# Scan of the chunked WKV recurrence: full-height score matmuls over a zero-filled U half, a halved mask for the k-to-r scores, and a fixed order for the matmul groups

A Trainium2 kernel in Tile, reviewed for correctness before it was run.

## The reference

~~~python
import jax, jax.numpy as jnp
from jax import lax
import numpy as np
D_MODEL = 1024
BATCH = 1
SEQ = 512
DEPTH = 1
DEC_BATCH = 8
DEC_SEQ = 1
PAST_LEN = 4096
PAGE_SIZE = 128
HEAD_SIZE = 64
N_HEADS = D_MODEL // HEAD_SIZE
DECAY_LORA = 64
ICLR_LORA = 64
GATE_LORA = 128
CONV_WIDTH = 3
D_FF = ((8 * D_MODEL // 3 + 127) // 128) * 128
PLE_DIM = 256
SHIFT_COLS = 3 * D_MODEL + DECAY_LORA + ICLR_LORA + GATE_LORA
CONV_COLS = 3 * D_MODEL
GATE_COLS = 2 * D_MODEL
IN_COLS = SHIFT_COLS + CONV_COLS + GATE_COLS
RMS_EPS = 1e-6
GN_EPS = 64e-5
NORM_EPS = 1e-12
kernel_name = "rwkv7_shortconv_gated_hybrid_step"
def rmsnorm(x, g):
    xf = x.astype(jnp.float32)
    y = xf * lax.rsqrt(jnp.mean(xf * xf, axis=-1, keepdims=True) + RMS_EPS) * g.astype(jnp.float32)
    return y.astype(x.dtype)
def swiglu(h, w_gate, w_up, w_down):
    return (jax.nn.silu(h @ w_gate) * (h @ w_up)) @ w_down
def split_cols(z, sizes):
    idx = np.cumsum(sizes)[:-1].tolist()
    return jnp.split(z, idx, axis=-1)
def wkv_step(S, inp):
    r_t, decay_t, k_t, v_t, kk_t, b_t = inp
    sa = jnp.einsum('bhvk,bhk->bhv', S, kk_t)
    S = (S * decay_t[:, :, None, :]
         - sa[..., None] * b_t[:, :, None, :]
         + v_t[..., None] * k_t[:, :, None, :])
    y = jnp.einsum('bhvk,bhk->bhv', S, r_t)
    return S, y
def rwkv7_branch(zs, S0, w_decay_up, decay_bias, w_iclr_up, iclr_bias, w_gate_up,
                 k_k, k_a, r_k, gn_w, gn_b):
    B, T, _ = zs.shape
    r, k, v, wd, ad, gd = split_cols(zs, [D_MODEL, D_MODEL, D_MODEL, DECAY_LORA, ICLR_LORA, GATE_LORA])
    f32 = jnp.float32
    w = -jax.nn.softplus(-(decay_bias + jnp.tanh(wd) @ w_decay_up).astype(f32)) - 0.5
    decay = jnp.exp(-jnp.exp(w))
    a = jax.nn.sigmoid((iclr_bias + ad @ w_iclr_up).astype(f32))
    g = jax.nn.sigmoid(gd) @ w_gate_up
    heads = lambda t: t.astype(f32).reshape(B, T, N_HEADS, HEAD_SIZE)
    kk = heads(k * k_k)
    kk = kk / jnp.maximum(jnp.linalg.norm(kk, axis=-1, keepdims=True), NORM_EPS)
    k_mod = k.astype(f32) * (1.0 + (a - 1.0) * k_a.astype(f32))
    rh, kh, vh, ah, dh = heads(r), heads(k_mod), heads(v), heads(a), heads(decay)
    bh = kk * ah
    tm = lambda t: jnp.moveaxis(t, 1, 0)
    S_new, ys = lax.scan(wkv_step, S0.astype(f32), (tm(rh), tm(dh), tm(kh), tm(vh), tm(kk), tm(bh)))
    y = jnp.moveaxis(ys, 0, 1)
    mean = jnp.mean(y, axis=-1, keepdims=True)
    var = jnp.mean(jnp.square(y - mean), axis=-1, keepdims=True)
    y = (y - mean) * lax.rsqrt(var + GN_EPS)
    y = y.reshape(B, T, D_MODEL) * gn_w.astype(f32) + gn_b.astype(f32)
    bonus = jnp.sum(rh * kh * r_k.astype(f32), axis=-1, keepdims=True) * vh
    y = (y + bonus.reshape(B, T, D_MODEL)).astype(zs.dtype) * g
    return y, S_new
def short_conv_branch(zc, conv0, conv_w):
    gb, gc, u = split_cols(zc, [D_MODEL, D_MODEL, D_MODEL])
    T = zc.shape[1]
    cu = gc * u
    full = jnp.concatenate([conv0.astype(cu.dtype), cu], axis=1)
    y = full[:, 0:T] * conv_w[0]
    for j in range(1, CONV_WIDTH):
        y = y + full[:, j:j + T] * conv_w[j]
    return gb * y, full[:, T:]
def decoder_layer(x, p, S0, shift0, conv0,
                  norm_ffn1, w_ffn1_gate, w_ffn1_up, w_ffn1_down,
                  norm_mix, w_in, mu_shift, w_decay_up, decay_bias, w_iclr_up, iclr_bias,
                  w_gate_up, k_k, k_a, r_k, gn_w, gn_b, conv_w, w_out,
                  norm_ffn2, w_ffn2_gate, w_ffn2_up, w_ffn2_down,
                  norm_ple, w_ple_gate, w_ple_proj):
    x = x + 0.5 * swiglu(rmsnorm(x, norm_ffn1), w_ffn1_gate, w_ffn1_up, w_ffn1_down)
    h = rmsnorm(x, norm_mix)
    z = h @ w_in
    z_sh, z_conv, z_gate = split_cols(z, [SHIFT_COLS, CONV_COLS, GATE_COLS])
    z_prev = jnp.concatenate([shift0[:, None, :].astype(z_sh.dtype), z_sh[:, :-1]], axis=1)
    zs = z_sh + mu_shift * (z_prev - z_sh)
    new_shift = z_sh[:, -1]
    y_a, S_new = rwkv7_branch(zs, S0, w_decay_up, decay_bias, w_iclr_up, iclr_bias, w_gate_up,
                              k_k, k_a, r_k, gn_w, gn_b)
    y_b, conv_new = short_conv_branch(z_conv, conv0, conv_w)
    g_a, g_b = split_cols(jax.nn.sigmoid(z_gate), [D_MODEL, D_MODEL])
    x = x + (g_a * y_a + g_b * y_b) @ w_out
    x = x + 0.5 * swiglu(rmsnorm(x, norm_ffn2), w_ffn2_gate, w_ffn2_up, w_ffn2_down)
    x = x + jax.nn.sigmoid(rmsnorm(x, norm_ple) @ w_ple_gate) * (p @ w_ple_proj)
    return x, S_new, new_shift, conv_new
def setup_inputs(seed: int = 0) -> dict:
    key = jax.random.key(seed)
    ks = iter(jax.random.split(key, 48))
    f32 = jnp.float32
    nrm = lambda shape, scale: jax.random.normal(next(ks), shape, f32) * scale
    gain = lambda shape: 1.0 + 0.05 * jax.random.normal(next(ks), shape, f32)
    L, D = DEPTH, D_MODEL
    return {
        "x_prompt": nrm((BATCH, SEQ, D), 1.0),
        "x_sample": nrm((DEC_BATCH, DEC_SEQ, D), 1.0),
        "p_prompt": nrm((DEPTH, BATCH, SEQ, PLE_DIM), 1.0),
        "p_sample": nrm((DEPTH, DEC_BATCH, DEC_SEQ, PLE_DIM), 1.0),
        "state_wkv": nrm((L, DEC_BATCH, N_HEADS, HEAD_SIZE, HEAD_SIZE), 0.1),
        "state_shift": nrm((L, DEC_BATCH, SHIFT_COLS), 1.0),
        "state_conv": nrm((L, DEC_BATCH, CONV_WIDTH - 1, D), 0.5),
        "norm_ffn1": gain((L, D)),
        "w_ffn1_gate": nrm((L, D, D_FF), D ** -0.5),
        "w_ffn1_up": nrm((L, D, D_FF), D ** -0.5),
        "w_ffn1_down": nrm((L, D_FF, D), D_FF ** -0.5),
        "norm_mix": gain((L, D)),
        "w_in": nrm((L, D, IN_COLS), D ** -0.5),
        "mu_shift": jax.random.uniform(next(ks), (L, SHIFT_COLS), f32),
        "w_decay_up": nrm((L, DECAY_LORA, D), DECAY_LORA ** -0.5),
        "decay_bias": nrm((L, D), 0.5),
        "w_iclr_up": nrm((L, ICLR_LORA, D), ICLR_LORA ** -0.5),
        "iclr_bias": nrm((L, D), 0.1),
        "w_gate_up": nrm((L, GATE_LORA, D), GATE_LORA ** -0.5),
        "k_k": 0.85 + nrm((L, D), 0.05),
        "k_a": gain((L, D)),
        "r_k": nrm((L, N_HEADS, HEAD_SIZE), 0.1),
        "gn_w": gain((L, D)),
        "gn_b": nrm((L, D), 0.02),
        "conv_w": nrm((L, CONV_WIDTH, D), CONV_WIDTH ** -0.5),
        "w_out": nrm((L, D, D), D ** -0.5),
        "norm_ffn2": gain((L, D)),
        "w_ffn2_gate": nrm((L, D, D_FF), D ** -0.5),
        "w_ffn2_up": nrm((L, D, D_FF), D ** -0.5),
        "w_ffn2_down": nrm((L, D_FF, D), D_FF ** -0.5),
        "norm_ple": gain((L, D)),
        "w_ple_gate": nrm((L, D, D), D ** -0.5),
        "w_ple_proj": nrm((L, PLE_DIM, D), PLE_DIM ** -0.5),
        "norm_final": gain((D,)),
    }
def reference(x_prompt, x_sample, p_prompt, p_sample, state_wkv, state_shift, state_conv,
              norm_ffn1, w_ffn1_gate, w_ffn1_up, w_ffn1_down,
              norm_mix, w_in, mu_shift, w_decay_up, decay_bias, w_iclr_up, iclr_bias,
              w_gate_up, k_k, k_a, r_k, gn_w, gn_b, conv_w, w_out,
              norm_ffn2, w_ffn2_gate, w_ffn2_up, w_ffn2_down,
              norm_ple, w_ple_gate, w_ple_proj, norm_final):
    xp, xs = x_prompt, x_sample
    bp = x_prompt.shape[0]
    wkv_p, sh_p, cv_p, wkv_s, sh_s, cv_s = [], [], [], [], [], []
    for i in range(DEPTH):
        lw = (norm_ffn1[i], w_ffn1_gate[i], w_ffn1_up[i], w_ffn1_down[i],
              norm_mix[i], w_in[i], mu_shift[i], w_decay_up[i], decay_bias[i], w_iclr_up[i], iclr_bias[i],
              w_gate_up[i], k_k[i], k_a[i], r_k[i], gn_w[i], gn_b[i], conv_w[i], w_out[i],
              norm_ffn2[i], w_ffn2_gate[i], w_ffn2_up[i], w_ffn2_down[i],
              norm_ple[i], w_ple_gate[i], w_ple_proj[i])
        S0p = jnp.zeros((bp, N_HEADS, HEAD_SIZE, HEAD_SIZE), state_wkv.dtype)
        sh0p = jnp.zeros((bp, SHIFT_COLS), state_shift.dtype)
        cv0p = jnp.zeros((bp, CONV_WIDTH - 1, D_MODEL), state_conv.dtype)
        xp, Sp, shp, cvp = decoder_layer(xp, p_prompt[i], S0p, sh0p, cv0p, *lw)
        xs, Ss, shs, cvs = decoder_layer(xs, p_sample[i], state_wkv[i], state_shift[i], state_conv[i], *lw)
        wkv_p.append(Sp.astype(state_wkv.dtype)); sh_p.append(shp.astype(state_shift.dtype)); cv_p.append(cvp.astype(state_conv.dtype))
        wkv_s.append(Ss.astype(state_wkv.dtype)); sh_s.append(shs.astype(state_shift.dtype)); cv_s.append(cvs.astype(state_conv.dtype))
    y_prompt = rmsnorm(xp, norm_final)
    y_sample = rmsnorm(xs, norm_final)
    new_wkv_prompt = jnp.stack(wkv_p, 0)
    new_shift_prompt = jnp.stack(sh_p, 0)
    new_conv_prompt = jnp.stack(cv_p, 0)
    new_wkv_sample = jnp.stack(wkv_s, 0)
    new_shift_sample = jnp.stack(sh_s, 0)
    new_conv_sample = jnp.stack(cv_s, 0)
    return (y_prompt, y_sample, new_wkv_prompt, new_shift_prompt, new_conv_prompt, new_wkv_sample, new_shift_sample, new_conv_sample)
_drawn_inputs = setup_inputs
def setup_inputs(seed=0):
    import zlib
    import numpy as np
    out = dict(_drawn_inputs(seed))
    spreads = {}
    factors = {'k_k': 81.296, 'gn_w': 4.448, 'gn_b': 8.0, 'norm_ffn2': 3.294, 'norm_ple': 148.627}
    for name, (base, spread) in spreads.items():
        noise = np.random.default_rng([zlib.crc32(name.encode()), seed]).standard_normal(out[name].shape)
        drawn = base * np.exp(spread * noise) if base else spread * noise
        out[name] = __import__('jax').numpy.asarray(drawn.astype(out[name].dtype))
    for name, factor in factors.items():
        out[name] = (out[name] * factor).astype(out[name].dtype)
    return out
~~~

## The kernel before

This version passed the check below.

Parts that the change does not touch are left out, as marked.

~~~python
import math
import numpy as np
import concourse.bass as bass
import concourse.tile as tile
from concourse import mybir
F32 = mybir.dt.float32
F32R = mybir.dt.float32r
I32 = mybir.dt.int32
AF = mybir.ActivationFunctionType
ALU = mybir.AluOpType
AX = mybir.AxisListType
P = 128
D = 1024
NT = 8
T = 512
B = 8
N = T + B
HN = N // 2
DFF = 2816
NF = DFF // P
FH = NF // 2
H = 16
C = 32
NC = T // C
NZ = 26
KAPPA = math.exp(-0.5)
_VECS = [
# ... lines 28 to 31 left out
_VOFF = {}
# ... lines 33 to 36 left out
NV = _o
def rsqrt(eng, pool, x, y):
    a = pool.tile([P, 16], F32, tag="nwt", name="nwt", bufs=2)[:x.shape[0], :x.shape[1]]
# ... lines 40 to 45 left out
def hybrid_step(tc, I, O):
    nc = tc.nc
    from contextlib import ExitStack
    with ExitStack() as top:
        gp = top.enter_context(tc.tile_pool(name="gp", bufs=1))
        wp = top.enter_context(tc.tile_pool(name="wp", bufs=3))
        pp = top.enter_context(tc.tile_pool(name="pp", bufs=1, space=bass.MemoryType.PSUM))
        dp = top.enter_context(tc.tile_pool(name="dp", bufs=1, space=bass.MemoryType.DRAM))
        X = [gp.tile([P, N], F32, tag=f"x{m}", name=f"x{m}") for m in range(NT)]
        vec = gp.tile([P, NV], F32, name="vec")
        cst = gp.tile([P, 2, P], F32, name="cst")
# ... lines 57 to 65 left out
        def mmps(name):
            return pp.tile([P, 512], F32, tag="mm", name=name, bufs=3)
        def mwps(name):
            return pp.tile([P, 512], F32, tag="mw", name=name, bufs=2)
        turn = [0]
        def fps(name):
            tag, bufs = (("mm", 3), ("mm", 3), ("mm", 3), ("xy", 2), ("xy", 2), ("us", 1))[turn[0] % 6]
            turn[0] += 1
            return pp.tile([P, 512], F32, tag=tag, name=name, bufs=bufs)
        def wload(src, nk, pool=wp, w=8):
            raw = pool.tile([P, w, P], F32, tag="raw", name="raw", bufs=2)
            nc.sync.dma_start(raw[:, :nk, :], src)
            return raw
        def wsplit(raw, nk, lo_eng, pool=wp, w=8):
            hi = pool.tile([P, w, P], F32R, tag="hi", name="hi", bufs=2)
            lo = pool.tile([P, w, P], F32R, tag="lo", name="lo", bufs=2)
# ... lines 82 to 91 left out
        HALF = (slice(0, HN), slice(HN, N))
        ALL = slice(0, N)
        def mm(w, x, name, consume, k0=0, k_outer=False):
            nk = w[2]
            ps = [None, None]
# ... lines 97 to 103 left out
        def run(jobs, lag=2):
            nxt = jobs[0][0]()
            queue = []
            for i, (_, x, consume, flags) in enumerate(jobs):
# ... lines 108 to 110 left out
                def later(ps, cs, consume=consume, n=0 if "s" in flags else lag):
                    queue.append((consume, ps, cs))
                    while len(queue) > n:
                        f, a, b = queue.pop(0)
# ... lines 115 to 125 left out
        def pair(pool, k):
            return (pool.tile([P, N], F32R, tag=f"xh{k}", name=f"xh{k}"),
                    pool.tile([P, N], F32R, tag=f"xl{k}", name=f"xl{k}"))
        GT = 87
        GROUPS = (0, GT, HN - GT)
        class Norm:
            def __init__(self, pool, eng=nc.vector):
                self.pool, self.eng = pool, eng
                self.ss = pool.tile([P, N], F32, tag="nss", name="nss")
                self.R = pool.tile([P, N], F32, tag="nR", name="nR")
                self.rs = [None, None]
            def add(self, m, cs=ALL):
                if m == 0:
                    sq = self.ss
                elif cs.start == 0:
                    sq = self.sq = self.pool.tile([P, N], F32, tag="nsq", name="nsq", bufs=2)
# ... lines 142 to 146 left out
            def rstd(self):
                for j, cs in enumerate(HALF):
                    ps = mwps("nsum")
                    nc.tensor.matmul(ps[:, :HN], lhsT=V("one").broadcast_to([P, P]), rhs=self.ss[:, cs], start=True, stop=True)
                    nc.scalar.activation(self.R[:, cs], ps[:, :HN], AF.Sqrt, bias=V("eps", 0), scale=1.0 / D)
                    nc.vector.reciprocal(self.R[:, cs], self.R[:, cs])
                return self.R
            def sums(self, j, after=None):
                ps = mwps("nsum")
                self.rs[j] = rs = gp.tile([P, 3], F32, tag="nrs", name="nrs", bufs=2)
                for i, g in enumerate(GROUPS):
                    nc.tensor.matmul(ps[:GT, i:i + 1], lhsT=self.ss[:, j * HN + g:j * HN + g + GT],
                                     rhs=V("one"), start=True, stop=True)
                got = nc.scalar.activation(rs[:GT], ps[:GT, 0:3], AF.Sqrt, bias=V("eps", 0)[:GT], scale=1.0 / D)
                if after is not None:
                    tc.add_manual_dep(got.ins, after.ins.name, mybir.DependencyInfo(
                        mybir.DependencyClass.NoSync, mybir.DependencyReason.DATA), reason="order")
                nc.vector.reciprocal(rs[:GT], rs[:GT])
            def spread(self, j):
                ps = mwps("nR")
                for i, g in enumerate(GROUPS):
                    nc.tensor.matmul(ps[:, g:g + GT], lhsT=self.rs[j][:GT, i:i + 1].broadcast_to([GT, P]),
                                     rhs=ident[:GT, :GT], start=True, stop=True)
                nc.scalar.activation(self.R[:, HALF[j]], ps[:, :HN], AF.Identity)
        def ffn(fp, wg, wu, wd, XS, R, htile, post):
# ... lines 172 to 174 left out
            def on_g(ps, cs):
                if not rr:
                    rr.append(R())
                if cs.start == 0:
                    keep["t"] = fp.tile([P, N], F32, tag="t1", name="t1", bufs=2)
                t1 = keep["t"]
                nc.vector.tensor_tensor(t1[:, cs], ps, rr[0][:, cs], ALU.mult)
                if cs.start:
                    keep["s"] = s = fp.tile([P, N], F32, tag="s", name="s", bufs=2)
                    nc.scalar.activation(s, t1, AF.Silu)
            for half in range(2):
                hs = []
                def on_u(ps, cs, hs=hs):
                    if cs.start == 0:
                        keep["u"] = fp.tile([P, N], F32, tag="u1", name="u1", bufs=2)
                    u1 = keep["u"]
                    nc.vector.tensor_tensor(u1[:, cs], ps, rr[0][:, cs], ALU.mult)
                    if cs.start:
# ... lines 193 to 195 left out
                        nc.gpsimd.tensor_tensor(hl, u1, hh[:].bitcast(F32), ALU.subtract)
                        hs.append((hh, hl))
                def on_d(ps, cs, m, half=half):
                    nc.vector.scalar_tensor_tensor(X[m][:, cs], ps, 0.5, X[m][:, cs], ALU.mult, ALU.add)
# ... lines 200 to 203 left out
                for f in range(half * FH, (half + 1) * FH):
                    jobs.append((prep(wg[f], NT), XS, on_g, ""))
                    jobs.append((prep(wu[f], NT), XS, on_u, "s" if f % FH == FH - 1 else ""))
                for m in range(NT):
                    jobs.append((prep(wd[m][:, half * FH:(half + 1) * FH, :], FH), hs,
                                 lambda ps, cs, m=m, f=on_d: f(ps, cs, m), "s" if m == NT - 1 else ""))
            return jobs
        ppd = dp.tile([NT, P, N], F32, name="ppd")
        with tc.tile_pool(name="f1", bufs=1) as fp:
            def h1(i):
                return (fp.tile([P, N], F32R, tag="hh", name="hh", bufs=13),
                        fp.tile([P, N], F32R, tag="hl", name="hl", bufs=13))
            warm = fp.tile([P, 1], F32, name="warm")
            nc.gpsimd.memset(warm, 0.0)
            nc.scalar.activation(warm, warm, AF.Identity)
            raw = fp.tile([P, FH, P], F32, tag="raw", name="raw", bufs=2)
            hi = fp.tile([P, FH, P], F32R, tag="hi", name="hi", bufs=2)
            lo = fp.tile([P, FH, P], F32R, tag="lo", name="lo", bufs=2)
# ... lines 222 to 227 left out
            XS = [pair(gp, m) for m in range(NT)]
            split(XS, 0, X[0], ALL, nc.vector, V("g_ffn1", 0))
            for m in range(1, NT):
                if m < 3:
                    ks = (slice(0, 2), slice(2, NT))[m - 1]
                    nc.scalar.activation(hi[:, ks], raw[:, ks], AF.Identity)
                    nc.vector.tensor_tensor(lo[:, ks], raw[:, ks], hi[:, ks].bitcast(F32), ALU.subtract)
# ... lines 235 to 248 left out
            for k in range(2):
                t = fp.tile([P, N], F32, tag="u1", name="pt", bufs=2)
                nc.sync.dma_start(t, I["pT"][k])
                px.append(h1(0))
                split(px, k, t, ALL, nc.gpsimd)
            def ple_proj():
                for m in range(NT):
                    w = (pw[m // 4][0], pw[m // 4][1], 2)
                    t = fp.tile([P, N], F32, tag="po", name="po", bufs=2)
# ... lines 258 to 266 left out
            def filler(n):
                for _ in range(n):
                    next(fill, None)
            HS = [pair(gp, m) for m in range(NT)]
            nrm2.sums(0)
# ... lines 272 to 276 left out
            for j, cs in enumerate(HALF):
                for m in range(NT):
                    t = fp.tile([P, HN], F32, tag="hx", name="hx", bufs=3)
# ... lines 280 to 283 left out
                    filler(1 - j)
                low0.append(fps("low"))
                for m in range(NT):
                    mm3(low0[j], lw, m, m, HS, cs, m == 0, m == NT - 1)
                filler(4)
        xd = dp.tile([NT, P, N], F32, name="xd")
        YM = []
        for m in range(NT):
            nc.sync.dma_start(xd[m], X[m])
            YM.append(gp.tile([P, N], F32, tag=f"x{m}", name=f"ym{m}"))
        with tc.tile_pool(name="mx", bufs=1) as mp:
            YS = []
            def ysplit(m):
                YS.append(pair(gp, m))
                split(YS, m, YM[m], ALL, nc.vector)
                X[m] = gp.tile([P, N], F32, tag=f"x{m}", name=f"x{m}")
                nc.sync.dma_start(X[m], xd[m])
            def wo_part():
                w = [wprep(I["wo"][m], NT, nc.vector) for m in range(2)]
                ps = [[mmps("wo"), mmps("wo")], [mmps("wo"), pp.tile([P, 512], F32, tag="xy", name="wo", bufs=2)]]
                for k in range(NT):
# ... lines 305 to 308 left out
                    yield 1.3, 0.0
                out.append(ps)
            out = []
            mix(tc, nc, mp, pp, dp, low0, wprep, mwps, mmps, V, VV, I, O, HS, YM, ysplit, wo_part,
                ident, pmask)
        with tc.tile_pool(name="f2", bufs=1) as fp:
            def h2(i):
                if i < NT:
                    return (gp.tile([P, N], F32R, tag=f"xh{i}", name="hh"),
                            gp.tile([P, N], F32R, tag=f"xl{i}", name="hl"))
                return (fp.tile([P, N], F32R, tag="hh", name="hh", bufs=4),
                        fp.tile([P, N], F32R, tag="hl", name="hl", bufs=4))
# ... lines 321 to 329 left out
            def post(m, cs):
                if cs.start == 0:
                    XS2.append(pair(fp, m))
                split(XS2, m, X[m], cs, nc.vector, V("g_ple", m))
                nrm2.add(m, cs)
# ... lines 335 to 337 left out
            def on_p(ps, cs, m):
                if not rr:
                    rr.append(nrm2.rstd())
                if cs.start == 0:
                    keep["t"] = fp.tile([P, N], F32, tag="t1", name="t1", bufs=2)
                    keep["s"] = fp.tile([P, N], F32, tag="s", name="s", bufs=2)
                    keep["q"] = fp.tile([P, N], F32, tag="u1", name="pq", bufs=2)
# ... lines 345 to 364 left out
            o = fp.tile([P, NT, N], F32, name="fo")
            POOL = (1, 3, 5)
# ... lines 367 to 375 left out
                        nc.gpsimd.tensor_tensor(o[:, m, cs], o[:, m, cs], nrm3.R[:, cs], ALU.mult)
                    else:
                        nc.vector.scalar_tensor_tensor(o[:, m, cs], X[m][:, cs], V("g_fin", m), nrm3.R[:, cs],
                                                       ALU.mult, ALU.mult)
                    if m % 2:
                        nc.sync.dma_start(O["y"][m - 1:m + 1, :, cs].rearrange("m p n -> p m n"), o[:, m - 1:m + 1, cs])
def mix(tc, nc, mp, pp, dp, low0, wprep, mwps, mmps, V, VV, I, O, HS, YM, ysplit, wo_part, ident, pmask):
    hh, hl = [a for a, _ in HS], [b for _, b in HS]
    v1, act, pool = nc.vector, nc.scalar, nc.gpsimd
    sft = mp.tile([P, NZ, B], F32, name="sft")
    cst8 = mp.tile([P, NT, 2, B], F32, tag="a", name="cst8")
    smask = mp.tile([P, T], F32, name="smask")
    nc.sync.dma_start(sft, I["sft"])
    nc.sync.dma_start(cst8, I["cv0"])
    nc.sync.dma_start(smask, I["smask"])
    nsh = mp.tile([P, NZ, B + 1], F32, name="nsh")
    omm = mp.tile([P, NZ], F32, name="omm")
    hka = mp.tile([P, 4, NT], F32, name="hka")
    v1.tensor_scalar(omm, VV("mu"), -1.0, 1.0, ALU.mult, ALU.add)
    v1.tensor_scalar(hka[:, 0, :], VV("k_a"), 0.5, None, ALU.mult)
    v1.tensor_scalar(hka[:, 1, :], VV("k_a"), -0.5, 1.0, ALU.mult, ALU.add)
    v1.tensor_scalar(hka[:, 2, :], VV("db"), 0.5, None, ALU.mult)
    v1.tensor_scalar(hka[:, 3, :], VV("ib"), 0.5, None, ALU.mult)
    v1.tensor_tensor(sft, sft, VV("mu").unsqueeze(2).broadcast_to([P, NZ, B]), ALU.mult)
    csum = mp.tile([P, NT, B], F32, name="csum")
    ctmp = mp.tile([P, NT, B], F32, tag="sg", name="ctmp")
    v1.tensor_tensor(csum, cst8[:, :, 0, :], VV("cw0").unsqueeze(2).broadcast_to([P, NT, B]), ALU.mult)
    v1.tensor_tensor(ctmp, cst8[:, :, 1, :], VV("cw1").unsqueeze(2).broadcast_to([P, NT, B]), ALU.mult)
    v1.tensor_tensor(csum, csum, ctmp, ALU.add)
    ncv = mp.tile([P, NT, 2 + 2 * B], F32, name="ncv")
    v1.tensor_copy(ncv[:, :, 2:2 + B], cst8[:, :, 1, :])
    smp = mp.tile([P, 6, NT, B], F32, name="smp")
    bonS = mp.tile([P, NT, B], F32, name="bonS")
    gS = mp.tile([P, NT, B], F32, name="gS")
    HP = (slice(0, 64), slice(64, 128))
    HALF = (slice(0, HN), slice(HN, N))
    def tt(name, bufs=1, w=N):
        return mp.tile([P, w], F32, tag=name, name=name, bufs=bufs)
    def wide(name, shape, bufs=2):
        return mp.tile([P] + shape, F32, tag=name, name=name, bufs=bufs)
# ... lines 416 to 419 left out
    def product(src, consume):
        if src is None:
            for j, cs in enumerate(HALF):
                consume(j, low0[j][:, :HN], cs)
# ... lines 424 to 426 left out
        for j, cs in enumerate(HALF):
            ps = mmps("big")
            for k in range(nk):
                nc.tensor.matmul(ps[:, :HN], lhsT=hi[:, k, :], rhs=hh[k][:, cs], start=k == 0, stop=False)
                nc.tensor.matmul(ps[:, :HN], lhsT=hi[:, k, :], rhs=hl[k][:, cs], start=False, stop=False)
                nc.tensor.matmul(ps[:, :HN], lhsT=lo[:, k, :], rhs=hh[k][:, cs], start=False, stop=k == nk - 1)
                if k == nk - 1:
                    consume(j, ps[:, :HN], cs)
                yield 0.333, 0.0
    def zshift(i, z):
        sh = tt("mp", 1, N + 1)
        pool.memset(sh[:, 0:1], 0.0)
        def consume(j, ps, cs):
# ... lines 440 to 443 left out
            v1.scalar_tensor_tensor(z[:, cs], ps, omm[:, i:i + 1], sh[:, cs], ALU.mult, ALU.add)
        return product(None if i == 24 else I["win"][i], consume)
    zz, done = {}, {}
    def rkv(p):
# ... lines 448 to 452 left out
    lora = [mp.tile([P, N], F32R, name=f"lora{i}") for i in range(2)]
    sgd = [mp.tile([P, N], F32R, name=f"sgd{i}") for i in range(2)]
# ... lines 455 to 466 left out
    def conv(p):
# ... lines 468 to 488 left out
        def on_g(j, ps, cs):
# ... lines 490 to 494 left out
            else:
                v1.scalar_tensor_tensor(y[:, cs], th[:, cs], 1.0, y[:, cs], ALU.add, ALU.mult)
                ts = slice(cs.start, min(cs.stop, T))
                pool.tensor_tensor(YM[p][:, ts], YM[p][:, ts], y[:, ts], ALU.add)
                if j == 1:
# ... lines 500 to 502 left out
    def gate(p):
        th = tt("gt")
        def on_g(j, ps, cs):
            act.activation(th[:, cs], ps, AF.Tanh, scale=0.5)
            ts = slice(cs.start, min(cs.stop, T))
            if j == 0:
                first.setdefault(p, "gate")
# ... lines 510 to 516 left out
        yield from product(I["win"][50 + p], on_g)
    mid, both = {}, {}
    st_out = {}
    GT = 104
    GROUPS = (slice(0, 4 * GT), slice(4 * GT, N))
# ... lines 522 to 525 left out
    def t2(name, w=N, tags=(None, None)):
        return [mp.tile([P, w], F32R, tag=t or name + x, name=name + x) for x, t in zip("hl", tags)]
    def small(w, x, cs, name, rows=slice(0, P)):
        ps = mwps(name)
        terms = [(w[0], x[0]), (w[0], x[1])] + [(y, x[0]) for y in w[1:]]
        for i, (a, b) in enumerate(terms):
            nc.tensor.matmul(ps[:, :HN], lhsT=a[rows], rhs=b[rows, cs], start=i == 0, stop=i == len(terms) - 1)
        return ps[:, :HN]
    blkr = mp.tile([P, P], F32R, name="blkr")
# ... lines 535 to 543 left out
    def stage(p):
# ... lines 545 to 548 left out
        for cs in HALF:
            ps, ps2 = (small(wdi, lora, cs, x, rows) for x, rows in zip(("dec", "icl"), HP))
            act.activation(sg[:, cs], ps, AF.Tanh, bias=hka[:, 2, p:p + 1], scale=0.5)
            act.activation(a[:, cs], ps2, AF.Tanh, bias=hka[:, 3, p:p + 1], scale=0.5)
# ... lines 553 to 558 left out
        eL = mp.tile([P, NC, C + 1], F32, tag="eL", name="eL")
        BK = mp.tile([P, NC, 2, C], F32, tag="BK", name="BK")
# ... lines 561 to 567 left out
        pool.tensor_tensor(km, km, k, ALU.mult)
        ps = mwps("kn")
        for i in range(5):
            nc.tensor.matmul(ps[:GT, 2 * i:2 * i + 2], lhsT=kn[:, i * GT:i * GT + GT], rhs=heads, start=True, stop=True)
        rs = mp.tile([P, 10], F32, tag="rs", name="rs", bufs=2)
        yield 0.5, 0.5
        rx = mp.tile([P, 10], F32, tag="rx", name="rx", bufs=2)
        v1.tensor_scalar(rx[:GT], ps[:GT, 0:10], 1e-24, None, ALU.max)
        rsqrt(v1, mp, rx[:GT], rs[:GT])
        yield 0.0, 2.0
        if p > 3:
            yield ("fin", p - 4) if p % 2 else ("gate", p - 3)
        yield ("r", p)
        if p % 2 == 0:
            both[p // 2] = [wide(n, [NC, 2, 64]) for n in ("AR", "UV")]
        ar, uv = both[p // 2]
        AR, UV = ar[:, :, p % 2, :].rearrange("p c (s t) -> p c s t", s=2), uv[:, :, p % 2, :]
        W = wide("W", [NC, 128], 4)
        lam = mp.tile([P, NC], F32, tag="lam", name="lam", bufs=4)
        v1.tensor_copy(lam, eL[:, :, C])
        v1.tensor_tensor(AR[:, :, 1, :], c3(r[:, :T]), eL[:, :, 1:], ALU.mult)
        kk = kn
        kps = [mwps("kn") for _ in GROUPS]
        for cs, ps in zip(GROUPS, kps):
            for g in range(cs.start, cs.stop, GT):
                i = g // GT
                for h, hp in enumerate(HP):
                    nc.tensor.matmul(ps[hp, g - cs.start:g - cs.start + GT], rhs=ident[:GT, :GT], start=True, stop=True,
                                     lhsT=rs[:GT, 2 * i + h:2 * i + h + 1].broadcast_to([GT, 64]))
        for cs, ps in zip(GROUPS, kps):
            v1.scalar_tensor_tensor(kk[:, cs], k[:, cs], V("k_k", p), ps[:, :cs.stop - cs.start], ALU.mult, ALU.mult)
        yield 1.0, 1.0
        v1.scalar_tensor_tensor(AR[:, :, 0, :], c3(kk[:, :T]), -1.0, eL[:, :, 0:C], ALU.mult, ALU.mult)
        yield 0.0, 1.5
        v1.scalar_tensor_tensor(a, a, 1.0, kk, ALU.add, ALU.mult)
# ... lines 603 to 606 left out
        sps = [mwps("sc") for _ in range(2)]
        for c0, ps in zip(range(0, NC, 8), sps):
            for c in range(c0, c0 + 8):
                o = (c - c0) * 64
                for hp in HP:
                    nc.tensor.matmul(ps[hp, o:o + 64], lhsT=fl(BK[hp, c]), rhs=ar[hp, c, p % 2, :], start=True, stop=True)
        for c0, ps in zip(range(0, NC, 8), sps):
            v1.tensor_tensor(W[:, c0:c0 + 8, 0:64], ps.rearrange("p (c x) -> p c x", x=64),
                             pmask[:, 0:64].unsqueeze(1).broadcast_to([P, 8, 64]), ALU.mult)
        yield 2.8, 1.2
        dm = dp.tile([2, NC, C, CH], F32, tag="dm", name="dm", bufs=2)
# ... lines 618 to 620 left out
        for s in range(2):
            pool.tensor_tensor(BK[:, :, s, :], BK[:, :, s, :], eL[:, :, C:C + 1].broadcast_to([P, NC, C]), ALU.mult)
        yield ("v", p)
        for i, src in ((0, r), (2, km), (3, vv), (4, kk)):
            pool.tensor_copy(smp[:, i, p, :], src[:, T:])
        v1.tensor_scalar(smp[:, 5, p, :], a[:, T:], 0.5, None, ALU.mult)
        rk = tt("sg")
        v1.scalar_tensor_tensor(rk, r, V("r_k", p), km, ALU.mult, ALU.mult)
# ... lines 629 to 634 left out
        pool.tensor_copy(bonS[:, p, :], bon[:, T:])
        v3 = c3(vv[:, :T])
        for h in range(2):
            for x in range(2):
                src = slice(64 * h + C * x, 64 * h + C * x + C)
                v1.transpose(UV[64 * h + C:64 * h + 64, :, C * x:C * x + C], v3[src])
                yield 0.0, 0.6
                for i in range(2):
                    v1.transpose(W[64 * h + C * i:64 * h + C * i + C, :, 64 + C * x:64 + C * x + C], BK[src, :, i, :])
                    yield 0.0, 0.6
        mid[p] = (W, lam, bon, dm)
    F4 = mp.tile([P, 8, C], F32, name="F4")
    Nz = mp.tile([P, NC, C], F32, name="Nz")
    pool.memset(F4, 0.0)
    pool.memset(Nz, 0.0)
    CH = C // 2
    UP = (slice(0, C), slice(64, 64 + C))
    def view(x, off, *dims):
        return bass.AP(x.tensor, x.offset + off, [x.ap[0]] + [list(d) for d in dims])
    def invert(p):
        W, lam, bon, dm = mid.pop(p)
        df = dp.tile([2, NC, C, C], F32, tag="df", name="df", bufs=2)
        Mr = mp.tile([P, C, CH], F32, tag="Mr", name="Mr")
        for g in range(4):
            nc.sync.dma_start(Mr[32 * g:32 * g + 32], dm.rearrange("h c j t -> (h c) j t"))
        for h in range(2):
            nc.sync.dma_start(Nz[64 * h:64 * h + CH, :, CH:], W[64 * h:64 * h + CH, :, CH:C])
        yield 0.0, 3.0
        ft = mp.tile([P, 2, 4, CH], F32, tag="ft", name="ft")
        FB, MB = 4 * C + CH, CH * CH
        for g in range(4):
            gsl = slice(32 * g, 32 * g + 32)
            v1.tensor_copy(view(F4[gsl], 0, (FB, 2), (C, 4), (1, CH)), view(Mr[gsl], g, (MB, 2), (4, 4), (CH, CH)))
        yield 0.0, 1.0
# ... lines 669 to 678 left out
        for g in range(4):
            nc.sync.dma_start(df.rearrange("h c (q g) t -> g (h c) q t", g=4)[g], F4[32 * g:32 * g + 32])
        for h, up in enumerate(UP):
            nc.sync.dma_start(W[up, :, 0:C], df[h].rearrange("c j t -> j c t"))
        yield 0.0, 6.0
        banks = []
        for c0 in range(0, NC, 8):
            ps = mwps("ft")
            for i in range(4):
                for odd in range(2):
                    for up in UP:
                        c = c0 + 2 * i + odd
                        qd = slice(up.start + C * odd, up.stop + C * odd)
                        nc.tensor.matmul(ps[qd, i * 128:i * 128 + 96], lhsT=W[up, c, 0:C], rhs=W[up, c, C:],
                                         start=i == 0, stop=False, skip_group_check=True)
                        nc.tensor.matmul(ps[qd, i * 128 + 96:(i + 1) * 128], lhsT=Nz[up, c, :], rhs=W[up, c, 0:C],
                                         start=False, stop=False, skip_group_check=True)
            banks.append(ps)
        yield 2.0, 0.8
        for c0, ps in zip(range(0, NC, 8), banks):
            GM = mp.tile([P, 4, 128], F32, tag="Mr", name="GM")
            act.activation(fl(GM), ps, AF.Identity)
            yield 0.0, 0.8
            for i in range(4):
                for odd in range(2):
                    for up in UP:
                        qd = slice(up.start + C * odd, up.stop + C * odd)
                        nc.tensor.matmul(ps[qd, i * 128:i * 128 + 96], lhsT=GM[qd, i, 96:], rhs=GM[qd, i, 0:96],
                                         start=False, stop=True, skip_group_check=True)
            for odd in range(2):
                for up in UP:
                    act.activation(W[up, c0 + odd:c0 + 8:2, C:], ps[up.start + C * odd:up.stop + C * odd].rearrange(
                        "p (c x) -> p c x", x=128)[:, :, 0:96], AF.Identity)
            yield 0.6, 0.8
        st_out[p] = (W, lam, bon)
    def scan(q):
        AR, UV = both[q]
        W, lam, _ = zip(st_out[2 * q], st_out[2 * q + 1])
        Y = AR
        S, prev = mp.tile([P, 2, 64], F32, tag="S", name="S", bufs=3), None
        pool.memset(S, 0.0)
        def at(ps, rows, e):
            return ps[rows, 64 * e:64 * e + 64]
        def cols(ps, rows):
            return ps[rows, 0:128].rearrange("p (e x) -> p e x", e=2)
        def y_part(c, xy):
            for e in range(2):
                for hp in HP:
                    nc.tensor.matmul(at(xy, slice(hp.start + C, hp.stop), e), lhsT=W[e][hp, c, C:64],
                                     rhs=UV[hp, c, e, :], start=False, stop=True, skip_group_check=True)
        def y_out(c, xy):
            if c % 2 == 0:
                act.activation(Y[:, c // 2], cols(xy, slice(0, P)), AF.Identity)
            else:
                for hp in HP:
                    act.activation(Y[hp.start:hp.start + C, c // 2], cols(xy, slice(hp.start + C, hp.stop)), AF.Identity)
        for c in range(NC):
            xy = pp.tile([P, 512], F32, tag="xy", name="xy", bufs=2)
            for e in range(2):
                for hp in HP:
                    nc.tensor.matmul(at(xy, hp, e), lhsT=AR[hp, c, e, :], rhs=S[hp, e, :], start=e == 0, stop=False,
                                     skip_group_check=True)
            for e in range(2):
                for h in range(2):
                    up, kp = slice(64 * h, 64 * h + C), slice(64 * h + C, 64 * h + 64)
                    nc.tensor.matmul(at(xy, up, e), lhsT=W[e][kp, c, 0:C], rhs=UV[kp, c, e, :], start=False, stop=True,
                                     skip_group_check=True)
            for up in (slice(0, C), slice(64, 64 + C)):
                v1.tensor_copy(UV[up, c], cols(xy, up))
            if c:
                y_part(c - 1, prev)
                y_out(c - 1, prev)
            prev = xy
            yield 0.76, 0.8
            ds = pp.tile([P, 512], F32, tag="us", name="ds")
            for e in range(2):
                for hp in HP:
                    nc.tensor.matmul(at(ds, hp, e), lhsT=W[e][hp, c, 64:], rhs=UV[hp, c, e, :], start=True, stop=True)
            S1 = mp.tile([P, 2, 64], F32, tag="S", name="S", bufs=3)
            for e in range(2):
                v1.scalar_tensor_tensor(S1[:, e, :], S[:, e, :], lam[e][:, c:c + 1], at(ds, slice(0, P), e),
                                        ALU.mult, ALU.add)
            S = S1
            yield 0.32, 0.8
        y_part(NC - 1, prev)
        y_out(NC - 1, prev)
        nc.sync.dma_start(O["wkvp"][2 * q:2 * q + 2].rearrange("q p v -> p q v"), S)
        yield 0.2, 0.5
    def fin(p):
        bon = st_out.pop(p)[-1]
        gup = tt("gup", 1, P)
        nc.sync.dma_start(gup, I["gup"][:, p * P:(p + 1) * P])
        gup = parts(gup, *t2("gu", P))
        NH = NC // 2
        Y = both[p // 2][0][:, :NH, p % 2, :]
        st = mp.tile([P, NH], F32, tag="st", name="st")
        y1 = both[p // 2][0][:, NH:].rearrange("p c e v -> p (c e v)")[:, p % 2 * T:p % 2 * T + T]
        y2 = y1.rearrange("p (c v) -> p c v", v=64)
        b1 = st.unsqueeze(2).broadcast_to([P, NH, 64])
        v1.tensor_reduce(st, Y, AX.X, ALU.add)
        v1.tensor_scalar(st, st, 1.0 / 64, None, ALU.mult)
        yield 0.0, 1.0
        v1.tensor_tensor(Y, Y, b1, ALU.subtract)
# ... lines 782 to 791 left out
        for c in range(NH):
            for hp in HP:
                nc.tensor.matmul(ps[hp, c * 64:(c + 1) * 64], lhsT=Y[hp, c, :], rhs=pmask[hp, 64:128],
                                 start=True, stop=True)
        act.activation(y1, ps, AF.Identity, scale=V("gn_w", p), bias=V("gn_b", p))
        pool.tensor_tensor(y1, y1, bon[:, :T], ALU.add)
        yield 1.4, 2.3
        for j, (cs, ps) in enumerate([(cs, small(gup, sgd, cs, "gu")) for cs in HALF]):
            ts = slice(cs.start, min(cs.stop, T))
            v1.scalar_tensor_tensor(y1[:, ts], y1[:, ts], 0.5, ps[:, :ts.stop - ts.start], ALU.mult, ALU.mult)
            if j == 1:
# ... lines 803 to 805 left out
    def sample():
        sdr = dp.tile([6, B, D], F32, name="sdr")
        for i in range(6):
            sg = mp.tile([B, 2, 512], F32, tag="BK", name="stg")
            for q in range(2):
                ps = mwps("st")
                for x in range(4):
                    nc.tensor.transpose(ps[0:B, x * P:(x + 1) * P], smp[:, i, 4 * q + x, :], ident)
                act.activation(sg[:, q, :], ps[0:B, :], AF.Identity)
                yield 0.43, 0.5
            nc.sync.dma_start(sdr[i], sg.rearrange("b q x -> b (q x)"))
        sv = mp.tile([P, 6, 64], F32, tag="km", name="sv")
        nc.sync.dma_start(sv, sdr.rearrange("i b (h k) -> (b h) i k", k=64))
        yield 0.0, 5.0
        ys = mp.tile([P, 64], F32, tag="eL", name="ys")
        VB = 8
# ... lines 822 to 825 left out
        for q in range(64 // VB):
            S = mp.tile([P, VB, 64], F32, tag="a" if q % 2 else "kn", name="sS")
            t = mp.tile([P, VB, 64], F32, tag="sg" if q % 2 else "mp", name="sT")
            sa = mp.tile([P, VB], F32, tag="sa", name="sa", bufs=2)
            vs = slice(q * VB, (q + 1) * VB)
            nc.sync.dma_start(S, I["wkv"][:, vs, :])
            v1.tensor_tensor(t, S, kb(4), ALU.mult)
# ... lines 833 to 844 left out
        sm = mp.tile([P, 2], F32, name="sm")
        sq = mp.tile([P, 64], F32, name="sq")
        v1.tensor_reduce(sm[:, 0:1], ys, AX.X, ALU.add)
        v1.tensor_scalar(sm[:, 0:1], sm[:, 0:1], 1.0 / 64, None, ALU.mult)
        v1.tensor_scalar(ys, ys, sm[:, 0:1], None, ALU.subtract)
        act.activation(sq, ys, AF.Square)
        v1.tensor_reduce(sm[:, 1:2], sq, AX.X, ALU.add)
        act.activation(sm[:, 1:2], sm[:, 1:2], AF.Sqrt, scale=1.0 / 64, bias=V("eps", 1))
        v1.reciprocal(sm[:, 1:2], sm[:, 1:2])
        v1.tensor_scalar(ys, ys, sm[:, 1:2], None, ALU.mult)
        ydr = dp.tile([B, D], F32, name="ydr")
        nc.sync.dma_start(ydr.rearrange("b (h k) -> (b h) k", k=64), ys)
        yb = mp.tile([B, D], F32, tag="BK", name="yb")
# ... lines 858 to 860 left out
        for p in range(NT):
            nc.tensor.transpose(ps[:, p * B:(p + 1) * B], yb[:, p * P:(p + 1) * P], ident[0:B, 0:B])
        yS = mp.tile([P, NT, B], F32, tag="ft", name="yS")
        def bc(n):
# ... lines 865 to 867 left out
        v1.tensor_tensor(yS, yS, bonS, ALU.add)
        yS_out.append(yS)
        yield 0.9, 1.0
    yS_out = []
# ... lines 872 to 876 left out
    LAG = 1.2
    WIN, DENSE, LIGHT = 8.0, 5500, 0.3
# ... lines 879 to 901 left out
    while any(todo.values()) or any(bigs.values()) or live:
        if not todo["big"] and "big" not in live:
            for q in bigs.values():
                if q and ok(q[0]):
                    todo["big"].append(q.pop(0))
                    break
        for row, q in todo.items():
            if row not in live and q and ok(q[0]):
                key = q.pop(0)
                live[row] = [max([t] + [done[x] for x in needs(*key)]), make[key[0]](key[1]), key, None]
        while recent and recent[0][0] < t - WIN:
            recent.pop(0)
        thin = sum(x[1] for x in recent) < DENSE
        for row in (["big"] if thin and t > 4 else []) + list(todo):
            c = live.get(row)
            if c is None:
                continue
            if c[3] is not None and c[3] in done:
                c[0], c[3] = max(c[0], done[c[3]]), None
            if c[3] is not None or c[0] > t + 1e-9:
                continue
            try:
# ... lines 924 to 926 left out
                else:
                    t += got[0]
                    if got[0]:
                        recent.append((t, 2400 * got[0] * (1.0 if row == "big" else LIGHT)))
                    c[0] = t + got[1] * (LAG if row != "big" else 1.0)
            except StopIteration:
# ... lines 933 to 935 left out
        else:
            t = max(t + 0.05, min([c[0] for c in live.values() if c[3] is None], default=t))
    nc.sync.dma_start(O["nsh"], nsh)
    nc.sync.dma_start(O["ncv"], ncv)
_OUTS = {
# ... lines 941 to 943 left out
def _constants():
    f = np.float32
    i = np.arange(P)
    ident = np.eye(P, dtype=f)
    blk = (i[:, None] // 64 == i[None, :] // 64).astype(f)
    s, j = (i // C) % 2, i % C
    pmask = np.where(s[None, :] == 0, j[:, None] < j[None, :], j[:, None] <= j[None, :]).astype(f)
    pmask[:, 64:] = (i[:, None] + 32) % 64 == i[None, :64]
    cst = np.stack([ident, pmask], 1)
    smask = np.tile((np.arange(T) % C != 0).astype(f), (P, 1))
    eps = np.tile(np.array([1e-6, 64e-5], f), (P, 1))
# ... lines 955 to 994 left out
def _build():
    import concourse.bacc as bacc
    return bacc.Bacc("TRN2", target_bir_lowering=False, num_devices=1)
def _trace(nc, arrays):
    I = {k: nc.dram_tensor(f"in_{k}", a.shape, mybir.dt.from_np(a.dtype), kind="ExternalInput").ap()
         for k, a in arrays.items()}
    O = {k: nc.dram_tensor(f"out_{k}", s, F32, kind="ExternalOutput").ap() for k, s in _OUTS.items()}
# ... lines 1002 to 1011 left out
~~~

## The change

The scan of each pair of tiles (`p` = 2q and 2q + 1) issues its score matmuls at full 64-row height, so that the first pass yields both the right-hand side for U and part of the output. The U rows of UV are zero-filled from a DRAM block of zeros when a pair's buffers are made, so the first pass sees only V. The mask of the k-to-r scores is halved because V now enters the output twice, once before and once after U is known. Matmuls that wait for the latest operand go first in their group, and the rest are ordered behind them so that the group issues without further stalls.

~~~diff
--- before.py
+++ after.py
@@ -387,8 +387,10 @@
     smask = mp.tile([P, T], F32, name="smask")
     nc.sync.dma_start(sft, I["sft"])
     nc.sync.dma_start(cst8, I["cv0"])
     nc.sync.dma_start(smask, I["smask"])
+    for h in range(2):
+        v1.tensor_scalar(pmask[64 * h + C:64 * h + 64, C:64], pmask[64 * h + C:64 * h + 64, C:64], 0.5, None, ALU.mult)
     nsh = mp.tile([P, NZ, B + 1], F32, name="nsh")
     omm = mp.tile([P, NZ], F32, name="omm")
     hka = mp.tile([P, 4, NT], F32, name="hka")
     v1.tensor_scalar(omm, VV("mu"), -1.0, 1.0, ALU.mult, ALU.add)
@@ -579,8 +581,10 @@
             yield ("fin", p - 4) if p % 2 else ("gate", p - 3)
         yield ("r", p)
         if p % 2 == 0:
             both[p // 2] = [wide(n, [NC, 2, 64]) for n in ("AR", "UV")]
+            for up in UP:
+                nc.sync.dma_start(both[p // 2][1][up].rearrange("p c e v -> p (c e v)"), zd)
         ar, uv = both[p // 2]
         AR, UV = ar[:, :, p % 2, :].rearrange("p c (s t) -> p c s t", s=2), uv[:, :, p % 2, :]
         W = wide("W", [NC, 128], 4)
         lam = mp.tile([P, NC], F32, tag="lam", name="lam", bufs=4)
@@ -646,8 +650,11 @@
     F4 = mp.tile([P, 8, C], F32, name="F4")
     Nz = mp.tile([P, NC, C], F32, name="Nz")
     pool.memset(F4, 0.0)
     pool.memset(Nz, 0.0)
+    zd = dp.tile([C, NC * 128], F32, name="zd")
+    for i in range(NC * 128 // 512):
+        nc.sync.dma_start(zd[:, i * 512:(i + 1) * 512], Nz[0:C].rearrange("p c j -> p (c j)"))
     CH = C // 2
     UP = (slice(0, C), slice(64, 64 + C))
     def view(x, off, *dims):
         return bass.AP(x.tensor, x.offset + off, [x.ap[0]] + [list(d) for d in dims])
@@ -718,31 +725,36 @@
         S, prev = mp.tile([P, 2, 64], F32, tag="S", name="S", bufs=3), None
         pool.memset(S, 0.0)
         def at(ps, rows, e):
             return ps[rows, 64 * e:64 * e + 64]
+        def behind(group):
+            for x in group[1:]:
+                tc.add_manual_dep(x.ins, group[0].ins.name, mybir.DependencyInfo(
+                    mybir.DependencyClass.NoSync, mybir.DependencyReason.DATA), reason="order")
         def cols(ps, rows):
             return ps[rows, 0:128].rearrange("p (e x) -> p e x", e=2)
         def y_part(c, xy):
             for e in range(2):
                 for hp in HP:
-                    nc.tensor.matmul(at(xy, slice(hp.start + C, hp.stop), e), lhsT=W[e][hp, c, C:64],
-                                     rhs=UV[hp, c, e, :], start=False, stop=True, skip_group_check=True)
+                    nc.tensor.matmul(at(xy, hp, e), lhsT=W[e][hp, c, 0:64], rhs=UV[hp, c, e, :], start=False, stop=True,
+                                     skip_group_check=True)
         def y_out(c, xy):
             if c % 2 == 0:
                 act.activation(Y[:, c // 2], cols(xy, slice(0, P)), AF.Identity)
             else:
                 for hp in HP:
                     act.activation(Y[hp.start:hp.start + C, c // 2], cols(xy, slice(hp.start + C, hp.stop)), AF.Identity)
         for c in range(NC):
             xy = pp.tile([P, 512], F32, tag="xy", name="xy", bufs=2)
+            group = []
+            for e in (1, 0):
+                for hp in HP:
+                    group.append(nc.tensor.matmul(at(xy, hp, e), lhsT=AR[hp, c, e, :], rhs=S[hp, e, :], start=e == 1,
+                                                  stop=False, skip_group_check=True))
+            behind(group)
             for e in range(2):
                 for hp in HP:
-                    nc.tensor.matmul(at(xy, hp, e), lhsT=AR[hp, c, e, :], rhs=S[hp, e, :], start=e == 0, stop=False,
-                                     skip_group_check=True)
-            for e in range(2):
-                for h in range(2):
-                    up, kp = slice(64 * h, 64 * h + C), slice(64 * h + C, 64 * h + 64)
-                    nc.tensor.matmul(at(xy, up, e), lhsT=W[e][kp, c, 0:C], rhs=UV[kp, c, e, :], start=False, stop=True,
+                    nc.tensor.matmul(at(xy, hp, e), lhsT=W[e][hp, c, 0:64], rhs=UV[hp, c, e, :], start=False, stop=True,
                                      skip_group_check=True)
             for up in (slice(0, C), slice(64, 64 + C)):
                 v1.tensor_copy(UV[up, c], cols(xy, up))
             if c:
@@ -750,11 +762,14 @@
                 y_out(c - 1, prev)
             prev = xy
             yield 0.76, 0.8
             ds = pp.tile([P, 512], F32, tag="us", name="ds")
+            group = []
             for e in range(2):
-                for hp in HP:
-                    nc.tensor.matmul(at(ds, hp, e), lhsT=W[e][hp, c, 64:], rhs=UV[hp, c, e, :], start=True, stop=True)
+                for hp in HP[::-1]:
+                    group.append(nc.tensor.matmul(at(ds, hp, e), lhsT=W[e][hp, c, 64:], rhs=UV[hp, c, e, :],
+                                                  start=True, stop=True))
+            behind(group)
             S1 = mp.tile([P, 2, 64], F32, tag="S", name="S", bufs=3)
             for e in range(2):
                 v1.scalar_tensor_tensor(S1[:, e, :], S[:, e, :], lam[e][:, c:c + 1], at(ds, slice(0, P), e),
                                         ALU.mult, ALU.add)
~~~

## The check

The check is the build for the chip, then a run in the instruction-level simulator with its race detector on. The run must end, and the outputs must be finite and agree with the reference within bounds. The ways it can end:

A. it passes
B. a data race: two accesses to the same memory (SBUF, PSUM or DRAM) that nothing orders, a PSUM bank conflict among them
C. a semaphore race: a wait that different increments can meet, or an increment or clear that is not ordered with a wait and can change what the wait sees
D. deadlock or hang: instructions wait on each other for ever, whether the build finds the cycle, the simulator stops, or the run times out
E. NaN or inf turns up in an output or on the way
F. wrong values: finite, but they differ from the reference by more than the check allows
G. a read of memory that was never written or still holds another tile's data, or an access out of bounds
H. the build refuses the kernel: no space, an operand or instruction that the hardware rules do not allow, or a check of the builder such as low-precision accumulation
I. the chip stops the program with an error

## The review, before the run

**Arithmetic of the doubled pass.** The first new matmul uses `lhsT=W[e][hp, c, 0:64]` with `UV[hp, c, e, :]`. With the U rows at zero, rows `up` receive AᵀS + W[kp,0:C]ᵀV, exactly the old right-hand side. Rows `kp` receive RᵀS + W[kp,C:64]ᵀV.

`y_part` then adds W[up,C:64]ᵀU plus W[kp,C:64]ᵀV again. Halving `pmask[64 * h + C:64 * h + 64, C:64]` makes the two V terms sum to one, and 0.5 is exact in fp32. In the code shown, the `kp` rows of columns C:64 are read only in the scan. `invert` touches `W[up, ...]`, `fin` uses `pmask[hp, 64:128]`, and `ds` uses columns 64 onward.

**Junk in the upper rows.** `y_part` now also accumulates into `xy[up]`, after `v1.tensor_copy(UV[up, c], cols(xy, up))` has taken U. The even-chunk `y_out` copies those rows into `Y[:, c // 2]`, and the following odd chunk overwrites them. The old code copied U there in the same way. W[up, c, 0:C] comes from `df` by DMA and is already a matmul operand in `invert`, so 0·W should not give NaN.

**Is UV[up] zero for every trip?** A pair has 16·2·64 = 2048 floats per row, and `zd` is [32, 2048], filled by four DMAs of 512 from `Nz[0:C]` (16·32 = 512). Both `up` slices are filled for every even p, so a reused slot is cleared again for q = 2 and 3. U of chunk c is written only after the first pass of chunk c has read it. The V transposes write only the `kp` rows.

**Nz.** It is memset, then read by the `zd` DMAs, and only later overwritten in `invert`. These are tracked tile accesses in program order. `zd` and `UP` are assigned before the driving loop starts any `stage`, as `CH` already was.

**Slots.** UV has two buffers, and its first write moves from the late transposes to a DMA just before the first AR write. UV of pair q−2 is free after its scan. AR of pair q−2 stays held through `fin`, since Y lives in it. The AR write at the same point already needed a later release, so the earlier UV claim adds no new cycle. No SBUF or PSUM is added.

**PSUM bits.** The xy group now runs e = 1 first, with `start=e == 1`, on both halves. That clears the bank's written bits in all four quadrants. The e = 0 matmuls then find clear bits and overwrite. The Trainium skill's PSUM page describes this clear as covering the whole 2 KiB bank, even for an output starting at column 64. The old code relied on the same property with the columns swapped. All 128 columns and 128 rows are written before any read.

**Order inside the groups.** This deserves the least trust. `behind` ties each later matmul to `group[0]` only, while (e=0, HP[1]) must also follow (e=1, HP[1]), which holds its start flag. They share a tile and a bank, so bank tracking keeps program order. Even without it, `group[0]` waits for `S[:, 1]`, so both would be ready together with the earlier one preferred. The edges point backward on one engine, in the same argument order as in `Norm.sums`, and form no cycle. For `ds` every matmul is start and stop on its own columns, so order does not affect values.

**PSUM conflicts.** `y_part` now writes quadrants that the U copy read. It also reads the copied UV, and the tile's same-bank tracking orders it after both copies. `xy` keeps two banks and `ds` one, with the same release points.

**Shapes.** K = 64 at partitions 0 and 64, M = 64 at the same output partitions, and mask slices starting at 32 and 96 are all legal.

Chances: A 0.86, B 0.03, C 0.01, D 0.03, E 0.01, F 0.03, G 0.01, H 0.02, I 0.00

Forecast: A

## The result

The version passed the check.

## An earlier try

An earlier version of this change failed with a data race:

~~~text
PsumBankConflict: PSUM bank conflict (core 0): PE WRITE(xy_6434) and the earlier PE WRITE(xy_6434) both use PSUM bank 5, partitions 0-31, and nothing orders them: the earlier instruction is PE instruction #4501 and engine PE is only synchronized with PE instructions through #4459. PSUM collision: two Tensor Engine matmuls from different row tiles (stationary operands at SBUF partitions 64 and 0, tiling mode 64x64) write the same PSUM bank quadrant (partitions 0-63 and 0-63) without ordering. The PE array runs different row tiles of one tiling mode concurrently; on trn2 this is NRT error 1004 (PSUM_COLLISION) at 4 or more fp32 columns per matmul and silently wrong sums at 1-2 columns. Order the two with a semaphore wait, or put them on different banks. (neuron-cc's scheduler fences such pairs, in a pass concourse does not run; Tile serializes the accesses to each PSUM bank.)
Prior Instruction I-6436 :  PE Matmult out=[dt.float32@xy_6434_set+64:[[512, 64], [1, 64]]] in=[dt.float32@S_6432_set+8256:[[128, 64], [1, 64]], dt.float32@AR_4764_set+131136:[[2048, 64], [1, 64]]] start_tensor_calc=True stop_tensor_calc=False tile_size=(64, 64) tile_position=(64, 0) 
[cut]
~~~

From that version to this one:

~~~diff
--- before.py
+++ after.py
@@ -606,20 +606,20 @@
         v1.scalar_tensor_tensor(a, a, 1.0, kk, ALU.add, ALU.mult)
         yield 0.0, 1.0
         v1.scalar_tensor_tensor(BK[:, :, 0, :], c3(a[:, :T]), 0.5, ei, ALU.mult, ALU.mult)
         v1.tensor_tensor(ei, c3(km[:, :T]), ei, ALU.mult)
         yield 0.0, 1.0
         sps = [mwps("sc") for _ in range(2)]
         for c0, ps in zip(range(0, NC, 8), sps):
             for c in range(c0, c0 + 8):
                 o = (c - c0) * 64
-                for h, hp in enumerate(HP):
-                    nc.tensor.matmul(ps[HP[h ^ p % 2], o:o + 64], lhsT=fl(BK[hp, c]), rhs=ar[hp, c, p % 2, :], start=True, stop=True)
+                for hp in HP:
+                    nc.tensor.matmul(ps[hp, o:o + 64], lhsT=fl(BK[hp, c]), rhs=ar[hp, c, p % 2, :], start=True, stop=True)
         for c0, ps in zip(range(0, NC, 8), sps):
             v1.tensor_tensor(W[:, c0:c0 + 8, 0:64], ps.rearrange("p (c x) -> p c x", x=64),
                              pmask[:, 0:64].unsqueeze(1).broadcast_to([P, 8, 64]), ALU.mult)
         yield 2.8, 1.2
         dm = dp.tile([2, NC, C, CH], F32, tag="dm", name="dm", bufs=2)
         for h in range(2):
             for b in (0, CH):
                 nc.sync.dma_start(dm[h, :, b:b + CH].rearrange("c j t -> j c t"), W[64 * h + b:64 * h + b + CH, :, b:b + CH])
         for s in range(2):
@@ -633,25 +633,24 @@
         rk = parts(rk, *t2("rk", N, ("kn", "a")))
         yield 0.0, 2.5
         bon = tt("bon", 4)
         for cs, ps in [(cs, small((blkr,), rk, cs, "bon")) for cs in HALF]:
             v1.tensor_tensor(bon[:, cs], vv[:, cs], ps, ALU.mult)
         yield 0.5, 1.0
         pool.tensor_copy(bonS[:, p, :], bon[:, T:])
         v3 = c3(vv[:, :T])
         for h in range(2):
-            to = 64 * (h ^ p % 2)
             for x in range(2):
                 src = slice(64 * h + C * x, 64 * h + C * x + C)
-                v1.transpose(UV[to + C:to + 64, :, C * x:C * x + C], v3[src])
+                v1.transpose(UV[64 * h + C:64 * h + 64, :, C * x:C * x + C], v3[src])
                 yield 0.0, 0.6
                 for i in range(2):
-                    v1.transpose(W[to + C * i:to + C * i + C, :, 64 + C * x:64 + C * x + C], BK[src, :, i, :])
+                    v1.transpose(W[64 * h + C * i:64 * h + C * i + C, :, 64 + C * x:64 + C * x + C], BK[src, :, i, :])
                     yield 0.0, 0.6
         mid[p] = (W, lam, bon, dm)
     F4 = mp.tile([P, 8, C], F32, name="F4")
     Nz = mp.tile([P, NC, C], F32, name="Nz")
     pool.memset(F4, 0.0)
     pool.memset(Nz, 0.0)
     zd = dp.tile([C, NC * 128], F32, name="zd")
     for i in range(NC * 128 // 512):
         nc.sync.dma_start(zd[:, i * 512:(i + 1) * 512], Nz[0:C].rearrange("p c j -> p (c j)"))
@@ -742,38 +741,38 @@
             if c % 2 == 0:
                 act.activation(Y[:, c // 2], cols(xy, slice(0, P)), AF.Identity)
             else:
                 for hp in HP:
                     act.activation(Y[hp.start:hp.start + C, c // 2], cols(xy, slice(hp.start + C, hp.stop)), AF.Identity)
         for c in range(NC):
             xy = pp.tile([P, 512], F32, tag="xy", name="xy", bufs=2)
             group = []
             for e in (1, 0):
-                for h, hp in enumerate(HP):
-                    group.append(nc.tensor.matmul(at(xy, HP[h ^ e], e), lhsT=AR[hp, c, e, :], rhs=S[hp, e, :], start=e == 1,
+                for hp in HP:
+                    group.append(nc.tensor.matmul(at(xy, hp, e), lhsT=AR[hp, c, e, :], rhs=S[hp, e, :], start=e == 1,
                                                   stop=False, skip_group_check=True))
             behind(group)
             for e in range(2):
                 for hp in HP:
                     nc.tensor.matmul(at(xy, hp, e), lhsT=W[e][hp, c, 0:64], rhs=UV[hp, c, e, :], start=False, stop=True,
                                      skip_group_check=True)
             for up in (slice(0, C), slice(64, 64 + C)):
                 v1.tensor_copy(UV[up, c], cols(xy, up))
             if c:
                 y_part(c - 1, prev)
                 y_out(c - 1, prev)
             prev = xy
             yield 0.76, 0.8
             ds = pp.tile([P, 512], F32, tag="us", name="ds")
             group = []
-            for h in (1, 0):
-                for e in range(2):
-                    group.append(nc.tensor.matmul(at(ds, HP[h ^ e], e), lhsT=W[e][HP[h], c, 64:], rhs=UV[HP[h], c, e, :],
+            for e in range(2):
+                for hp in HP[::-1]:
+                    group.append(nc.tensor.matmul(at(ds, hp, e), lhsT=W[e][hp, c, 64:], rhs=UV[hp, c, e, :],
                                                   start=True, stop=True))
             behind(group)
             S1 = mp.tile([P, 2, 64], F32, tag="S", name="S", bufs=3)
             for e in range(2):
                 v1.scalar_tensor_tensor(S1[:, e, :], S[:, e, :], lam[e][:, c:c + 1], at(ds, slice(0, P), e),
                                         ALU.mult, ALU.add)
             S = S1
             yield 0.32, 0.8
         y_part(NC - 1, prev)
@@ -800,21 +799,21 @@
         yield 0.0, 0.8
         v1.tensor_reduce(st, y2, AX.X, ALU.add)
         act.activation(st, st, AF.Sqrt, scale=1.0 / 64, bias=V("eps", 1))
         yield 0.0, 1.2
         v1.reciprocal(st, st)
         v1.tensor_tensor(Y, Y, b1, ALU.mult)
         yield 0.0, 1.0
         ps = mwps("yt")
         for c in range(NH):
-            for h, hp in enumerate(HP):
-                yp = HP[h ^ p % 2]
-                nc.tensor.matmul(ps[hp, c * 64:(c + 1) * 64], lhsT=Y[yp, c, :], rhs=pmask[yp, 64:128], start=True, stop=True)
+            for hp in HP:
+                nc.tensor.matmul(ps[hp, c * 64:(c + 1) * 64], lhsT=Y[hp, c, :], rhs=pmask[hp, 64:128],
+                                 start=True, stop=True)
         act.activation(y1, ps, AF.Identity, scale=V("gn_w", p), bias=V("gn_b", p))
         pool.tensor_tensor(y1, y1, bon[:, :T], ALU.add)
         yield 1.4, 2.3
         for j, (cs, ps) in enumerate([(cs, small(gup, sgd, cs, "gu")) for cs in HALF]):
             ts = slice(cs.start, min(cs.stop, T))
             v1.scalar_tensor_tensor(y1[:, ts], y1[:, ts], 0.5, ps[:, :ts.stop - ts.start], ALU.mult, ALU.mult)
             if j == 1:
                 act.activation(gS[:, p, :], ps[:, T - cs.start:], AF.Identity, scale=0.5)
         yield 0.66, 1.0
~~~

## Which parts matter

Each of these was run through the same check:

- the change without its part at lines 583 to 583 (from `ar, uv = both[p // 2]`) of the kernel before: read memory that it had not written, or went out of bounds ("RuntimeError: Attempt to read data for sbuf tensor UV_4765 (id: 459) accessed memory that's potentially conflicting with /   - hh_2953 (line 214, ")
- the change without its part at lines 727 to 728 (from `nc.tensor.matmul(at(xy, slice(hp.start + C, hp.stop), e), lhsT=W[e][hp`) of the kernel before: passed the check
- the change without its part at lines 737 to 756 (from `for e in range(2):`) of the kernel before: gave wrong values ("output 0 (1, 512, 1024): relative error 2.048e-01 (under 2e-2 is asked for); farthest at (0, 231, 898): 0.9580398797988892 for -0.7555255889892578 / output 1 (8, 1, 1024): relative error 3.662e-06 (under 2e-2 is asked for); farthest at (5, 0, 532): -0.20874114334583282 for -0.20880736410617828 / output 2 (1, 1, 16, 64, 64): relative error 8.342e-06 (under 2e-2 is asked for); farthest at (0, 0, 15, 4, 14): -3.377411127090454 for -3.377481698989868")

## Why

**One row tile per output half.** This is the property that the earlier try lacked. There the first group wrote `at(xy, HP[h ^ e], e)`, so for e = 1 the operands at partitions 64–127 wrote output partitions 0–63. The printed prior instruction shows it: S and AR read from partition 64 on, output at column 64, `tile_position=(64, 0)`. A matmul with its stationary operand at partition 0 wrote the same bank and quadrants, and the detector reported that nothing orders the two. The later instruction is cut off; the e = 0, h = 0 matmul of that group fits.

The passing version writes `at(xy, hp, e)` from `AR[hp, c, e, :]` and `S[hp, e, :]`. The V pass and `y_part` also take `W[e][hp, ...]` and `UV[hp, ...]` to `at(xy, hp, e)`. Every write to `xy` partitions 0–63 therefore comes from row tile 0, and every write to 64–127 from row tile 64. The `ds`, `sc` and `yt` matmuls also keep `hp` on both sides.

**The doubled V term.** The first pass gives rows `kp` RᵀS + MᵀV, where M is the masked block `W[kp, C:64]`. `y_part` adds MᵀV again, together with the U term. Halving `pmask[64 * h + C:64 * h + 64, C:64]` makes the two sum to one.

The run with the old scan loops and the new mask shows the coupling. Output 0 is off by 2.048e-01, while output 1 stays at 3.662e-06 and output 2 at 8.342e-06. That is what half a V term in the output rows gives: U is formed from columns 0:C of the mask, which are not halved, so the state stays right. Halving the columns 0:C as well would have spoiled U and the state (not run).

**Zeros in the U rows.** The first pass reads all 64 rows of `UV[hp, c, e, :]` before `v1.tensor_copy(UV[up, c], cols(xy, up))` has written the U half. The two DMAs from `zd` supply those rows. Without them the simulator stopped on a read of `UV_4765` that conflicted with `hh_2953`. The DMAs sit with the allocation under `if p % 2 == 0:`, so each of the four pairs is filled, including q = 2 and 3, which take used slots of the two buffers. Sizes agree: NC·2·64 = 2048 per row, filled in `zd` by four pieces of 512.

**The start flag.** The first group runs e = 1 before e = 0, and `start=e == 1` moved with it. A start clears the written bits of the whole bank over the quadrants it writes. Had `start=e == 0` stayed with the new order, the e = 0 start would have cleared the bits of the e = 1 columns, and the V pass would have overwritten their AᵀS and RᵀS terms (not run).

**The wider `y_part`.** It now also adds into the `up` rows, after U was copied out. The even `y_out` puts these rows into `Y[:, c // 2]`, and the odd chunk that follows overwrites them. The run with the old `y_part` also passed, so this part is not needed for right values.

**Not settled.** No run drops the halved mask or `behind` alone. `behind` ties (e=0, HP[1]) to `group[0]`, not to (e=1, HP[1]), which holds that half's start. The passing values show that the order came out right, and no printed run shows which edge secured it.

## On a chip

The simulator pass leaves open whether the `behind` order gains time on a chip; nothing shown settles that. The moved start flag rests on the page "PSUM — Partial Sum Buffer" of the Trainium skill, which reports from measurements on trn2 that a start clears a whole bank over the quadrants written. That no two row tiles write one bank quadrant in the scan rests on the code.

## The review in hindsight

The forecast was right. Two steps decided it: the arithmetic of the doubled pass ("Halving ... makes the two V terms sum to one") and the check that both `up` slices are filled for every even p. The runs with parts left out agree with both.

There is one real gap. Under "PSUM conflicts" the review weighed `y_part` against the VectorE copy and counted banks and release points. The hazard that the earlier try met is TensorE against TensorE: two row tiles writing one bank quadrant. The fact that closes it appears only as a legality note: "K = 64 at partitions 0 and 64, M = 64 at the same output partitions".

The review also leaned on "bank tracking keeps program order". The earlier try's message says that nothing ordered two writes to one bank of one `xy` tile, so program order would not have protected matmuls from different row tiles. Here the matmuls in question share a row tile, so that hazard does not arise between them, and the passing values show that their order held.

## What to carry to other kernels

When small matmuls are regrouped, list for each PSUM bank and quadrant the start partition of every stationary operand that writes it. Two row tiles of one tiling mode that write one bank quadrant need something that orders them, and being in the same Tile tile did not supply it in the failed try. When a matmul is widened over rows not yet computed, check that those rows are zeroed anew for every use of the buffer, and that any term now added twice is scaled to match, with no other reader of the scaled values. If the matmuls of an accumulation group are reordered, move the start flag to the matmul that now comes first in each bank and quadrant, and check that this order is kept.
